# A change to a kernel

A Trainium2 kernel in raw Bass. Each change is traced through the code before it is run; then its result is given, and at the end why.

## The inputs

From the reference program:

~~~python
D_MODEL = 1024
BATCH = 1
SEQ = 256
DEPTH = 2
GRID_W = 64
Q_BLOCK = 128
HEAD_DIM = 64
ROPE_THETA = 10000.0
EPS = 1e-6
NEG_INF = -1e30
A_HEADS = 8
A_KV_HEADS = 2
B_HEADS = 8
B_BRANCHES = ((128, 1), (512, 4), (2048, 16))
NUM_BUCKETS = 32
REL_MAX_DISTANCE = 1024
C_HEADS = 16
C_Q_RANK = 256
C_KV_RANK = 128
C_NOPE_DIM = 64
C_ROPE_DIM = 32
C_V_DIM = 64
D_FF = 4 * D_MODEL
A_Q_W = A_HEADS * HEAD_DIM
A_KV_W = A_KV_HEADS * HEAD_DIM
B_W = B_HEADS * HEAD_DIM
AB_IN_W = A_Q_W + 2 * A_KV_W + 3 * B_W
AB_OUT_IN = A_Q_W + B_W
C_DOWN_W = C_Q_RANK + C_KV_RANK + C_ROPE_DIM
C_QK_DIM = C_NOPE_DIM + C_ROPE_DIM
C_OUT_IN = C_HEADS * C_V_DIM
N_EVEN = (DEPTH + 1) // 2
N_ODD = DEPTH // 2
N_MIXERS = 4
RMS_EPS = 1e-6
D_FF_2 = ((8 * D_MODEL // 3 + 255) // 256) * 256
DA_HEAD_DIM = 64
DA_HEADS = D_MODEL // (2 * DA_HEAD_DIM)
DA_QBLOCK = 128
RT_HEADS = 4
RT_KEY_DIM = D_MODEL // RT_HEADS
RT_VAL_DIM = 2 * RT_KEY_DIM
RT_CHUNK = 128
SG_WIDTH = 3 * D_MODEL
SG_GROUPS = 8
def setup_inputs(seed=0):
    out = dict(first_inputs(seed))
    for name, value in second_inputs(seed + 1).items():
        if name != "x":
            out[name + "_2"] = value
    return out
def setup_inputs(seed=0):
    import zlib
    import numpy as np
    out = dict(_drawn_inputs(seed))
    spreads = {}
    factors = {'norm_mix_g': 4.603,
     'a_q_norm_g': 8.0,
     'a_k_norm_g': 8.0,
     'c_q_norm_g': 8.0,
     'c_kv_norm_g': 4.633,
     'ffn1_norm_2': 3.913,
     'ffn2_norm_2': 5.488,
     'da_q_gain_2': 7.313,
     'da_k_gain_2': 7.709,
     'da_subln_2': 10.739,
     'rt_subln_2': 58.045}
    for name, (base, spread) in spreads.items():
        noise = np.random.default_rng([zlib.crc32(name.encode()), seed]).standard_normal(out[name].shape)
        drawn = base * np.exp(spread * noise) if base else spread * noise
        out[name] = __import__('jax').numpy.asarray(drawn.astype(out[name].dtype))
    for name, factor in factors.items():
        out[name] = (out[name] * factor).astype(out[name].dtype)
    return out
~~~

## The kernel

This version passes the check below. Parts that the changes do not touch are left out, as marked.

~~~python
from contextlib import ExitStack
import math
import numpy as np
import concourse.bass as bass
from concourse import mybir
F32 = mybir.dt.float32
F32R = mybir.dt.float32r
BF16 = mybir.dt.bfloat16
ALU = mybir.AluOpType
ACT = mybir.ActivationFunctionType
AX_X = mybir.AxisListType.X
P = 128
T = 256
TB = T // P
D = 1024
KC = D // P
SLAB = 2048
IN_W = SLAB // KC
OUT_K = SLAB // D
RAW = 6
SPLIT = 3
EPS = 1e-6
WARM = 9
FINAL_Q = 4
HD = 64
A_HEADS, B_HEADS, C_HEADS, DA_HEADS, RT_HEADS = 8, 8, 16, 8, 4
C_NOPE, C_ROPE, C_RANK = 64, 32, 256
C_QK = C_NOPE + C_ROPE
RT_DV = 512
D_FF = 4096
D_FF2 = 2816
NB = 32
BRANCHES = ((128, 1), (512, 4), (2048, 16))
LAM_INIT = 0.8 - 0.6 * math.exp(0.0)
REL = 512
WIN = 384
MLP_G = D_FF // IN_W
SWI_G = D_FF2 // IN_W
STAGES = [
    ("ab_in", 9), ("ab_out", 4), ("mlp0", 2 * MLP_G),
    ("c_in", 5), ("c_out", 4), ("mlp1", 2 * MLP_G),
    ("swi0", 3 * SWI_G), ("da_in", 12), ("da_out", 4), ("swi1", 3 * SWI_G),
    ("swi2", 3 * SWI_G), ("rt_in", 24), ("rt_out", 8), ("swi3", 3 * SWI_G),
]
FIRST = {}
_n = 0
for _name, _count in STAGES:
    FIRST[_name] = _n
    _n += _count
SLABS = _n
ROOT_NORMS = (0, 2, 5, 6, 7, 8, 9, 10)
STATS = {}
ROOTS = {}
_n = 0
_m = 0
for _s in range(11):
    STATS[_s] = _n
    ROOTS[_s] = _m
    _n += 3
    _m += _s in ROOT_NORMS
FED = {}
_n = 0
for _name, _count in STAGES:
    if _name[:3] in ("mlp", "swi"):
        FED[_name] = _n
        _n += MLP_G if _name[:3] == "mlp" else SWI_G
SUMS = {}
SIDES = {}
ACTED = {}
_n = 0
_k = 0
_m = 0
for _name, _count in STAGES:
    if _name[:3] in ("mlp", "swi"):
        SUMS[_name] = _n
        SIDES[_name] = _k
        ACTED[_name] = _m
        _n += MLP_G if _name[:3] == "mlp" else 3 * SWI_G
        _k += MLP_G if _name[:3] == "mlp" else 2 * SWI_G
        _m += 0 if _name[:3] == "mlp" else SWI_G
C_ID, C_ONES, C_BLK, C_ROTA, C_ROTC, C_FLIP = (k * P for k in range(6))
C_HOT = 6 * P
C_CNT = C_HOT + REL
C_TAB = C_CNT + REL
C_DEC = C_TAB + 4 * T + TB * T
C_ALL = C_DEC + RT_HEADS * TB * T
G_AQ, G_AK, G_CQ, G_CKV, G_DQ, G_DK, G_SUB, G_RT = 0, 1, 2, 4, 5, 6, 7, 8
G_ALL = G_RT + RT_HEADS * RT_DV // P
def after(static, i, step):
    return static if i is None else i * step + static
def program(nc, weights, x, gains, columns, consts, rel_bias, lam, rope_gain, scratch, out):
    with ExitStack() as ctx:
        def sb(name, shape, dt=F32):
            return ctx.enter_context(nc.sbuf_tensor(name, shape, dt))
        def sem(name):
            return ctx.enter_context(nc.semaphore(name))
        raw = sb("raw", [P, RAW, SLAB])
        whi = sb("whi", [P, SPLIT, SLAB], F32R)
# ... lines 99 to 106 stand in the diff
        big = sb("big", [P, 40 * T])
        gain = sb("gain", [P, D])
        mats = sb("mats", [P, 4 * P])
        tabs = sb("tabs", [P, 2048])
        cols = sb("cols", [P, G_ALL])
        first_in = sb("first_in", [P, KC + P])
        first_cols, ident = first_in[:, 0:KC], first_in[:, KC:KC + P]
        zero = sb("zero", [P, 512], BF16)
        eps = sb("eps", [P, 1])
        ssq = sb("ssq", [P, 3])
        final_ssq = sb("final_ssq", [P, 3])
        final_eps = sb("final_eps", [P, TB])
        final_std = sb("final_std", [P, TB])
        final_rstd = sb("final_rstd", [P, TB])
        table_sb = sb("table_sb", [P, 2])
        std8 = sb("std8", [P, 2, 8])
        rstd8 = sb("rstd8", [P, 2, 8])
        half_sum = sb("half_sum", [P, 1])
        mean_eps = sb("mean_eps", [P, 2, TB])
        scale_out = sb("scale_out", [P, 2, TB])
        eps_raw = sb("eps_raw", [P, TB])
        std = sb("std", [P, TB])
        rstd = sb("rstd", [P, TB])
        mx = sb("mx", [P, 4, TB])
        nmx = sb("nmx", [P, 4, TB])
        den = sb("den", [P, 4, TB])
        rden = sb("rden", [P, 4, TB])
        rlam = sb("rlam", [P, 2, TB])
        ls = sb("ls", [P, 8])
        ones, blk, rota, rotc = (mats[:, k * P:(k + 1) * P] for k in range(4))
        cosC, sinC = (tabs[:, k * T:(k + 1) * T] for k in (2, 3))
        lamb = tabs[:, 6 * T:7 * T]
        decay = tabs[:, 0:RT_HEADS * TB * T].rearrange("p (h n) -> p h n", h=RT_HEADS)
        ups = ctx.enter_context(nc.psum_tensor("ups", [P, 4, 512], F32))
        up = [ups[:, k, :] for k in range(4)]
        accs = ctx.enter_context(nc.psum_tensor("accs", [P, 4, 512], F32))
        raw_loaded = [sem(f"raw_loaded{k}") for k in range(RAW)]
        hi_ready = sem("hi_ready")
        lo_ready = sem("lo_ready")
        slab_used = sem("slab_used")
        x_loaded = [sem(f"x_loaded{t}") for t in range(TB)]
        gain_loaded = sem("gain_loaded")
        mats_loaded = sem("mats_loaded")
        tabs_loaded = sem("tabs_loaded")
        cols_loaded = sem("cols_loaded")
        lam_loaded = sem("lam_loaded")
        filled = sem("filled")
        acc_ready = sem("acc_ready")
        h_ready = sem("h_ready")
        sum_ready = sem("sum_ready")
        half_ready = sem("half_ready")
        std_ready = sem("std_ready")
        rstd_ready = sem("rstd_ready")
        xn_ready = sem("xn_ready")
        turned = sem("turned")
        xh_ready = sem("xh_ready")
        xl_ready = sem("xl_ready")
        out_stored = sem("out_stored")
        SEMS = {}
        def S(name):
            if name not in SEMS:
                SEMS[name] = sem(name)
            return SEMS[name]
        def W(part, n, k, lo, hi, width=IN_W):
            return part[:, n % SPLIT, k * width + lo:k * width + hi]
        def first_high(act, part):
            half = slice(part * SLAB // 2, (part + 1) * SLAB // 2)
            if part == 0:
                act.wait_ge(S("first_half"), 16)
            else:
                act.wait_ge(raw_loaded[0], 16)
            nc.scalar.copy(whi[:, 0, half], raw[:, 0, half]).then_inc(S("first_half") if part == 0 else hi_ready, 1)
        def first_low(dve, part):
            half = slice(part * SLAB // 2, (part + 1) * SLAB // 2)
            if part == 0:
                dve.wait_ge(S("first_half"), 17)
            else:
                dve.wait_ge(hi_ready, 1)
            nc.vector.tensor_tensor(wlo[:, 0, half], raw[:, 0, half], whi[:, 0, half].bitcast(F32),
                                    ALU.subtract).then_inc(S("first_half") if part == 0 else lo_ready, 1)
        def split_high(act, m, i=None):
            act.wait_ge(raw_loaded[m % RAW], after(16 * (m // RAW + 1), i, 16))
            if m >= SPLIT:
                act.wait_ge(slab_used, after(m - SPLIT + 1, i, RAW))
            nc.scalar.copy(whi[:, m % SPLIT, :], raw[:, m % RAW, :]).then_inc(hi_ready, 1)
        def split_low(dve, m, i=None):
            dve.wait_ge(hi_ready, after(m + 1, i, RAW))
            nc.vector.tensor_tensor(wlo[:, m % SPLIT, :], raw[:, m % RAW, :],
                                    whi[:, m % SPLIT, :].bitcast(F32),
                                    ALU.subtract).then_inc(lo_ready, 1)
        def three(out_ap, sh, sl, mh, ml, first, last):
            nc.tensor.matmul(out_ap, sh, mh, start=first, stop=False)
            nc.tensor.matmul(out_ap, sh, ml, start=False, stop=False)
            return nc.tensor.matmul(out_ap, sl, mh, start=False, stop=last)
        def project_features(n, bank, blocks=(0, 1)):
            for j in blocks:
                for k in range(KC):
                    mm = three(bank[:, j * T:(j + 1) * T],
                               W(whi, n, k, j * P, (j + 1) * P), W(wlo, n, k, j * P, (j + 1) * P),
                               xh[:, k, :], xl[:, k, :], k == 0, k == KC - 1)
            return mm
        def project_wide(n, banks, blocks=(0, 1)):
            for j in blocks:
                bank = banks[j]
                for k in range(KC):
# ... lines 212 to 219 stand in the diff
            return mm
        def project_tokens(n, bank, lo=0, hi=IN_W, blocks=range(TB)):
            w = hi - lo
            for t in blocks:
                for k in range(KC):
                    mm = three(bank[:, t * w:(t + 1) * w],
                               xh[:, k, t * P:(t + 1) * P], xl[:, k, t * P:(t + 1) * P],
                               W(whi, n, k, lo, hi), W(wlo, n, k, lo, hi), k == 0, k == KC - 1)
            return mm
        def project_out(n, fh, fl, first=False, last=False, blocks=range(TB), halves=range(2),
                        rows=range(OUT_K)):
            for t in blocks:
                for k in rows:
                    for half in halves:
                        sl = slice(half * 512, half * 512 + 512)
                        mm = three(accs[:, 2 * t + half, :],
                                   fh(k)[:, t * P:(t + 1) * P], fl(k)[:, t * P:(t + 1) * P],
                                   W(whi, n, k, sl.start, sl.stop, D),
                                   W(wlo, n, k, sl.start, sl.stop, D),
                                   first and k == 0, last and k == OUT_K - 1)
            return mm
        def last_slabs(pe, n, f0, f1, q, ready=None, between=None, begun=False):
            if not begun:
                pe.wait_ge(lo_ready, n + 1)
                project_out(n, *f0, blocks=(0,))
                if between:
                    between()
                project_out(n, *f0, blocks=(1,), halves=(0,))
            pe.wait_ge(lo_ready, n + 2)
            if ready:
                ready()
            project_out(n + 1, *f1, last=True, blocks=(0,)).then_inc(acc_ready, 1)
            project_out(n + 1, *f1, last=True, blocks=(1,), halves=(0,)).then_inc(acc_ready, 1)
            project_out(n, *f0, blocks=(1,), halves=(1,)).then_inc(slab_used, 1)
            if q is not None:
                turn_block(pe, q, 0)
                project_out(n + 1, *f1, last=True, blocks=(1,), halves=(1,), rows=(0,))
                turn_part(pe, q, 2)
                project_out(n + 1, *f1, last=True, blocks=(1,), halves=(1,), rows=(1,)).then_inc(slab_used, 1)
            else:
                project_out(n + 1, *f1, last=True, blocks=(1,), halves=(1,)).then_inc(slab_used, 1)
        def stay_warm(count):
            for _ in range(count):
                nc.tensor.matmul(up[3][:, :], zero[:, 0:P], zero[:, :], start=True, stop=True)
        def first_tokens(pe, n, q, bank):
            def part(t, first, low):
                for k in range(first, first + 4):
                    dst = bank[:, t * T:(t + 1) * T]
                    if low:
                        mm = nc.tensor.matmul(dst, xl[:, k, t * P:(t + 1) * P], W(whi, n, k, 0, T), start=False,
                                              stop=k == KC - 1)
                    else:
                        nc.tensor.matmul(dst, xh[:, k, t * P:(t + 1) * P], W(whi, n, k, 0, T), start=k == 0,
                                         stop=False)
                        nc.tensor.matmul(dst, xh[:, k, t * P:(t + 1) * P], W(wlo, n, k, 0, T), start=False,
                                         stop=False)
                return mm if low else None
            pe.wait_ge(lo_ready, n + 1)
            pe.wait_ge(xh_ready, 4 * q + 1)
            part(0, 0, False)
            pe.wait_ge(xl_ready, 4 * q + 1)
            part(0, 0, True)
            pe.wait_ge(xh_ready, 4 * q + 2)
            part(0, 4, False)
            pe.wait_ge(xl_ready, 4 * q + 2)
            part(0, 4, True)
            turn_part(pe, q, 3)
            pe.wait_ge(xh_ready, 4 * q + 3)
            part(1, 0, False)
            pe.wait_ge(xl_ready, 4 * q + 3)
            part(1, 0, True)
            pe.wait_ge(xh_ready, 4 * q + 4)
            part(1, 4, False)
            pe.wait_ge(xl_ready, 4 * q + 4)
            return part(1, 4, True)
        def first_block(pe, bank):
            def part(t, first, sides):
                for k in range(first, first + 4):
                    act, weight = (xl if sides == "lh" else xh), (wlo if sides == "hl" else whi)
                    mm = nc.tensor.matmul(bank[:, t * T:(t + 1) * T], act[:, k, t * P:(t + 1) * P],
                                          W(weight, 0, k, 0, T), start=k == 0 and sides == "hh",
                                          stop=k == KC - 1 and sides == "hl")
# ... lines 302 to 325 left out
        def second_slab(pe, n, bank):
            for t in range(TB):
                dst = bank[:, t * T:(t + 1) * T]
                pe.wait_ge(hi_ready, n + 1)
                for k in range(KC):
                    nc.tensor.matmul(dst, xh[:, k, t * P:(t + 1) * P], W(whi, n, k, 0, T), start=k == 0, stop=False)
                    nc.tensor.matmul(dst, xl[:, k, t * P:(t + 1) * P], W(whi, n, k, 0, T), start=False, stop=False)
                pe.wait_ge(lo_ready, n + 1)
                for k in range(KC):
                    mm = nc.tensor.matmul(dst, xh[:, k, t * P:(t + 1) * P], W(wlo, n, k, 0, T), start=False,
                                          stop=k == KC - 1)
            return mm
        def first_wide(pe, n, q):
            def part(first, low):
                for j in range(2):
                    bank = accs[:, j, 0:T]
                    for k in range(first, first + 4):
                        if low:
                            mm = nc.tensor.matmul(bank, W(whi, n, k, j * P, (j + 1) * P), xl[:, k, :],
                                                  start=False, stop=k == KC - 1)
                        else:
                            nc.tensor.matmul(bank, W(whi, n, k, j * P, (j + 1) * P), xh[:, k, :],
                                             start=k == 0, stop=False)
                            nc.tensor.matmul(bank, W(wlo, n, k, j * P, (j + 1) * P), xh[:, k, :],
# ... lines 350 to 404 left out
        def take_high(act, q, parts):
            for b in parts:
# ... lines 407 to 409 left out
                nc.scalar.copy(xh[:, c:c + 4, t * P:(t + 1) * P],
                               up[b][:, :].rearrange("p (c n) -> p c n", c=4)).then_inc(xh_ready, 1)
        def first_side(act, parts):
            for b in parts:
                t, c0 = b // 2, 4 * (b % 2)
                act.wait_ge(turned, b + 1)
                for c in range(4):
                    ins = nc.scalar.activation(xh[:, c0 + c, t * P:(t + 1) * P], up[b][:, c * P:(c + 1) * P],
                                               ACT.Copy, scale=first_cols[:, c0 + c:c0 + c + 1])
                ins.then_inc(xh_ready, 1)
        def first_rest(dve, parts):
            for b in parts:
                t, c0 = b // 2, 4 * (b % 2)
                dve.wait_ge(xh_ready, b + 1)
                for c in range(4):
                    side = xh[:, c0 + c, t * P:(t + 1) * P].bitcast(F32)
                    ins = nc.vector.scalar_tensor_tensor(xl[:, c0 + c, t * P:(t + 1) * P], up[b][:, c * P:(c + 1) * P],
# ... lines 427 to 517 left out
        def take_low(dve, q, parts):
            for b in parts:
# ... lines 520 to 522 left out
                nc.vector.tensor_tensor(xl[:, c:c + 4, t * P:(t + 1) * P],
                                        up[b][:, :].rearrange("p (c n) -> p c n", c=4),
                                        xh[:, c:c + 4, t * P:(t + 1) * P].bitcast(F32),
# ... lines 526 to 778 left out
        def ab_high(c):
            return hidh[:, c // 2, c % 2, :] if c < 6 else xh[:, c, :]
        def ab_low(c):
            return hidl[:, c // 2, c % 2, :] if c < 6 else xl[:, c, :]
# ... lines 783 to 911 left out
        def ab_scalar(act):
            def high(s):
# ... lines 914 to 958 left out
            high(2)
            v_copy(0, va, P)
            root(0)
            high(3)
            square(1)
            high(4)
# ... lines 965 to 968 left out
            high(5)
# ... lines 970 to 977 left out
            for c in range(1, 8):
# ... lines 979 to 990 left out
                high(5 + c)
# ... lines 992 to 995 left out
            high(13)
# ... lines 997 to 1131 left out
        def c_tensor(pe):
# ... lines 1133 to 1138 left out
            def queries(s, w, bank):
                for m in range(2):
                    j = 2 * w + m
                    for k in range(2):
                        mm = three(bank[:, m * T:(m + 1) * T],
                                   W(whi, n_c + s, k, j * P, (j + 1) * P, 768),
                                   W(wlo, n_c + s, k, j * P, (j + 1) * P, 768),
                                   cqh[:, k, :], cql[:, k, :], k == 0, k == 1)
                return mm
            def keys(w, bank):
                n = n_c + 3
                for m in range(2):
                    j = 2 * w + m
                    mm = three(bank[:, m * T:(m + 1) * T], whi[:, n % SPLIT, j * P:(j + 1) * P],
                               wlo[:, n % SPLIT, j * P:(j + 1) * P], ckh, ckl, True, True)
                return mm
            def vals(t, hf, bank):
                n = n_c + 3
                sl = slice(1024 + hf * 512, 1536 + hf * 512)
                return three(bank, ckh[:, t * P:(t + 1) * P], ckl[:, t * P:(t + 1) * P],
                             whi[:, n % SPLIT, sl], wlo[:, n % SPLIT, sl], True, True)
            def query_turn(s, bank):
                pe.wait_ge(S("c_taken"), (1, 7)[s])
                nc.tensor.matmul(bank, rotc, q_ropes, start=True, stop=True).then_inc(S("c_qrot"), 1)
# ... lines 1163 to 1291 left out
        def c_scalar(act):
# ... lines 1293 to 1300 left out
            def ropes(bank):
                nc.scalar.copy(q_ropes, bank).then_inc(S("c_taken"), 1)
            def heads(dst, first, bank):
                nc.scalar.copy(dst[:, first:first + 2, :], bank.rearrange("p (c n) -> p c n", c=2)
# ... lines 1305 to 1317 left out
            def o_high(c):
                act.wait_ge(S("att_o"), C_BASE + 2 * c + 2)
                nc.scalar.copy(xh[:, c, :], value_bank[:, 0:T]).then_inc(S("att_o_high"), 1)
# ... lines 1321 to 1408 left out
        def c_vector(dve):
            def query_rope(s, bank):
                dve.wait_ge(S("c_qrot"), s + 1)
                dve.wait_ge(S("c_qrope") if s else S("c_krope"), 1)
                turned_q = bank.rearrange("p (c n) -> p c n", c=2)
# ... lines 1414 to 1420 left out
            def v_copy(t, hf, bank):
                nc.vector.tensor_copy(vc[:, t, hf * 512:hf * 512 + 512], bank).then_inc(S("c_v"), 1)
# ... lines 1423 to 1437 left out
            def o_low(c):
                dve.wait_ge(S("att_o_high"), C_BASE // 2 + c + 1)
                nc.vector.tensor_tensor(xl[:, c, :], value_bank[:, 0:T], xh[:, c, :].bitcast(F32),
# ... lines 1441 to 1551 left out
        def o_turned_bank(r):
            return up[2] if r < PAIRS - 1 else up[0]
        def o_high_of(r):
            return hidh[:, r, :, :] if r < 3 else xh[:, 6:8, :]
        def o_low_of(r):
            return hidl[:, r, :, :] if r < 3 else xl[:, 6:8, :]
        def o_features(r):
            return (lambda k: o_high_of(r)[:, k, :]), (lambda k: o_low_of(r)[:, k, :])
        def da_tensor(pe):
            def qk_part(p, part, t):
# ... lines 1562 to 1569 left out
                for k in range(4):
                    mm = three(qk_rows(t), xh[:, 4 * part + k, t * P:(t + 1) * P],
                               xl[:, 4 * part + k, t * P:(t + 1) * P],
                               W(whi, n_d + s, k, 0, 512, 512), W(wlo, n_d + s, k, 0, 512, 512),
# ... lines 1574 to 1637 left out
            def turn_o(r):
# ... lines 1639 to 1643 left out
                for hd in range(2):
                    for t in range(TB):
                        mm = nc.tensor.transpose(o_turned_bank(r)[:, hd * T + t * P:hd * T + (t + 1) * P],
# ... lines 1647 to 1668 left out
                values(u)
                turn_prob(u + 1)
                v_part(p, 0)
                turn_qk("q", p)
                turn_qk("k", p)
                v_part(p, 1)
                values(u + 1)
                if p < PAIRS - 1:
                    scores(u + 2)
            pe.wait_ge(lo_ready, n_do + 1)
            pe.wait_ge(S("d_normed"), 2 * PAIRS)
            pe.wait_ge(S("d_taken"), 2 * PAIRS - 1)
            pe.wait_ge(S("d_o_low"), 1)
            project_out(n_do, *o_features(0), first=True, blocks=(1,), halves=(0,))
            scores(6)
            project_out(n_do, *o_features(0), first=True, blocks=(1,), halves=(1,))
            pe.wait_ge(S("d_v"), PAIRS)
            project_out(n_do, *o_features(0), first=True, blocks=(0,)).then_inc(slab_used, 1)
            scores(7)
            turn_o(2)
            pe.wait_ge(lo_ready, n_do + 2)
            pe.wait_ge(S("d_o_low"), 2)
            project_out(n_do + 1, *o_features(1), blocks=(0,))
            project_out(n_do + 1, *o_features(1), blocks=(1,), halves=(0,))
            turn_prob(6)
            turn_prob(7)
            project_out(n_do + 1, *o_features(1), blocks=(1,), halves=(1,)).then_inc(slab_used, 1)
            values(6)
            values(7)
            pe.wait_ge(S("d_o_low"), 3)
            last_slabs(pe, n_do + 2, o_features(2), o_features(3), 6, between=lambda: turn_o(3),
                       ready=lambda: pe.wait_ge(S("d_o_low"), 4))
        def da_scalar(act):
            def high(s):
                split_high(act, n_d + s)
            def v_copy(p):
                act.wait_ge(slab_used, n_d + 3 * p + 3)
                if p >= 2:
                    act.wait_ge(S("d_values"), 2 * (p - 1))
                act.wait_ge(rstd_ready, ROOTS[6] + 1)
                for t in range(TB):
                    ins = nc.scalar.activation(vd[:, p % 2, t, :], v_bank[:, t * T:(t + 1) * T], ACT.Copy,
                                               scale=rstd[:, t:t + 1])
                ins.then_inc(S("d_v"), 1)
            def square(p, t):
                if t == 0:
                    act.wait_ge(S("qk_first"), p + 1)
                else:
                    act.wait_ge(slab_used, n_d + 3 * p + 2)
                if p >= 1:
                    act.wait_ge(S("d_sums"), 2 * p + t - 1)
                nc.scalar.activation(sq_tok[:, t, :], qk_rows(t), ACT.Square).then_inc(S("d_sq"), 1)
            def root(p, t):
                act.wait_ge(S("d_sums"), 2 * p + t + 1)
                act.wait_ge(S("scale_ready"), SCALES.index("eps") + 1)
                nc.scalar.activation(std8[:, t, :], ssum8[:, t, :], ACT.Sqrt, bias=eps_raw[:, t:t + 1],
                                     scale=1.0 / HD).then_inc(S("d_std"), 1)
            def take(kind, p):
                act.wait_ge(S("d_qk_turned"), qk(kind, p) + 1)
                g = G_DQ if kind == "q" else G_DK
                nc.scalar.activation(qkd[kind][:, 2 * (p % 2):2 * (p % 2) + 2, :].rearrange("p c n -> p (c n)"),
                                     qk_bank[kind], ACT.Copy, scale=cols[:, g:g + 1]).then_inc(S("d_taken"), 1)
            def exps(u):
                act.wait_ge(S("d_neg_max"), u + 1)
                for m in range(2):
                    for b in range(TB):
                        piece = probd[:, u % 2, m, span(b)]
                        at = 2 * (u % 2) + m
                        nc.scalar.activation(piece, piece, ACT.Exp, bias=nmx[:, at, b:b + 1], scale=HD ** -0.5,
                                             accum_out=den[:, at, b:b + 1]).then_inc(S("d_exp"), 1)
            def prob_copy(u):
                act.wait_ge(S("d_prob_turned"), u + 1)
                if u >= 2:
                    act.wait_ge(S("d_values"), u - 1)
                nc.scalar.copy(turned_prob[:, u % 2, :], prob_bank(u)[:, 0:CAUSAL]).then_inc(S("d_prob_taken"), 1)
            def o_square(r):
                act.wait_ge(S("d_values"), 2 * r + 2)
                nc.scalar.activation(oq_tok, o_bank[:, :], ACT.Square).then_inc(S("d_o_sq"), 1)
            def o_root(r):
                act.wait_ge(S("d_o_mean"), r + 1)
# ... lines 1749 to 1755 stand in the diff
            high(3)
            square(0, 0)
            square(0, 1)
            root(0, 0)
            root(0, 1)
            high(4)
            take("q", 0)
            take("k", 0)
            for p in range(1, PAIRS):
                u, s = 2 * (p - 1), 3 * p
                if p >= 2:
                    o_square(p - 2)
                v_copy(p - 1)
                if p >= 2:
                    o_root(p - 2)
                bring_table(ACT.Exp)
                if p == 1:
                    lambda_scalar(act)
                exps(u)
                high(s + 2)
                if p >= 2:
                    o_high(p - 2)
                exps(u + 1)
                bring_table(ACT.Sqrt)
                prob_copy(u)
                square(p, 0)
                high(s + 3)
                square(p, 1)
                root(p, 0)
                root(p, 1)
                high(s + 4)
                take("q", p)
                take("k", p)
                prob_copy(u + 1)
            o_square(2)
            v_copy(3)
            o_root(2)
            bring_table(ACT.Exp)
            exps(6)
            high(14)
            o_high(2)
            exps(7)
            high(15)
            prob_copy(6)
            prob_copy(7)
            bring_table(ACT.Sqrt)
            o_square(3)
            o_root(3)
            o_high(3)
            high(16)
        def da_vector(dve):
            def low(s):
                split_low(dve, n_d + s)
            def sums(p, t):
                dve.wait_ge(S("d_sq"), 2 * p + t + 1)
                nc.vector.tensor_reduce(ssum8[:, t, :], sq_tok[:, t, :].rearrange("p (g n) -> p g n", n=HD),
                                        AX_X, ALU.add).then_inc(S("d_sums"), 1)
            def normed(p, t):
                dve.wait_ge(S("d_std"), 2 * p + t + 1)
                nc.vector.reciprocal(rstd8[:, t, :], std8[:, t, :]).then_inc(S("d_rstd"), 1)
                dve.wait_ge(S("d_rstd"), 2 * p + t + 1)
                if p >= 1:
                    dve.wait_ge(S("d_qk_turned"), 2 * p)
                dst = qk_tok[:, :, t * T:(t + 1) * T].rearrange("p r (g n) -> p r g n", n=HD)
                unit = qk_rows(t).rearrange("p (r g n) -> p r g n", r=2, n=HD)
                by = rstd8[:, t, :].rearrange("p (r g) -> p r g", r=2).unsqueeze(3).broadcast_to([P, 2, 4, HD])
                nc.vector.tensor_tensor(dst, unit, by, ALU.mult).then_inc(S("d_normed"), 1)
            def biased(u):
                dve.wait_ge(S("d_slope"), u + 1)
                if u >= 2:
                    dve.wait_ge(S("d_prob_turned"), u - 1)
                for m in range(2):
                    dve.wait_ge(S("d_scores"), 2 * u + m + 1)
                    for b in range(TB):
                        nc.vector.tensor_tensor_reduce(
                            probd[:, u % 2, m, span(b)], score_banks[m][:, span(b)], slope_dist[:, u % 2, span(b)],
                            1.0, -3.0e38, ALU.add, ALU.max, mx[:, 2 * (u % 2) + m, b:b + 1]
                        ).then_inc(S("d_biased"), 1)
                dve.wait_ge(S("d_biased"), 4 * (u + 1))
                at = slice(2 * (u % 2), 2 * (u % 2) + 2)
                nc.vector.tensor_scalar(nmx[:, at, :], mx[:, at, :], -(HD ** -0.5), None, ALU.mult
                                        ).then_inc(S("d_neg_max"), 1)
            def combined(u):
                at, r, hd = 2 * (u % 2), u // 2, u % 2
                dve.wait_ge(S("d_exp"), 4 * (u + 1))
                nc.vector.reciprocal(rden[:, u % 2, :], den[:, at + 1, :]).then_inc(S("d_rden"), 1)
                nc.vector.scalar_tensor_tensor(oeps[:, r % 2, :, hd], den[:, at, :], EPS, den[:, at, :],
                                               ALU.mult, ALU.mult).then_inc(S("d_oeps"), 1)
                dve.wait_ge(S("d_rden"), u + 1)
                nc.vector.scalar_tensor_tensor(rlam[:, u % 2, :], den[:, at, :], ls[:, 3:4], rden[:, u % 2, :],
                                               ALU.mult, ALU.mult).then_inc(S("d_rlam"), 1)
                dve.wait_ge(S("d_rlam"), u + 1)
                for b in range(TB):
                    first = probd[:, u % 2, 0, span(b)]
                    nc.vector.scalar_tensor_tensor(first, probd[:, u % 2, 1, span(b)], rlam[:, u % 2, b:b + 1],
                                                   first, ALU.mult, ALU.add).then_inc(S("d_probs"), 1)
            def o_mean(r):
                dve.wait_ge(S("d_o_sq"), r + 1)
                nc.vector.tensor_reduce(osum[:, :], oq_tok.rearrange("p (g n) -> p g n", n=P), AX_X, ALU.add
                                        ).then_inc(S("d_o_sum"), 1)
                dve.wait_ge(S("d_o_sum"), r + 1)
                dve.wait_ge(S("d_oeps"), 2 * r + 2)
                nc.vector.scalar_tensor_tensor(omean[:, :], osum[:, :], 1.0 / P,
                                               oeps[:, r % 2, :, :].rearrange("p t h -> p (t h)"),
                                               ALU.mult, ALU.add).then_inc(S("d_o_mean"), 1)
            def o_normed(r):
                dve.wait_ge(S("d_o_std"), r + 1)
                nc.vector.reciprocal(orstd[:, :], ostd[:, :]).then_inc(S("d_o_rstd"), 1)
                dve.wait_ge(S("d_o_rstd"), r + 1)
                if r >= 1:
                    dve.wait_ge(S("d_o_turned"), r)
                nc.vector.tensor_tensor(on_tok.rearrange("p (g n) -> p g n", n=P),
                                        o_bank[:, :].rearrange("p (g n) -> p g n", n=P),
                                        orstd[:, :].unsqueeze(2).broadcast_to([P, 4, P]),
# ... lines 1870 to 1878 stand in the diff
            dve.wait_ge(half_ready, STATS[6] + 3)
            nc.vector.tensor_scalar(eps_raw[:, :], mean_eps[:, 0, :], EPS, None, ALU.mult
                                    ).then_inc(S("scale_ready"), 1)
            lambda_sums(dve)
            low(3)
            sums(0, 0)
            sums(0, 1)
            normed(0, 0)
            normed(0, 1)
            low(4)
            for p in range(1, PAIRS):
                u, s = 2 * (p - 1), 3 * p
                if p >= 2:
                    o_mean(p - 2)
                biased(u)
                if p >= 2:
                    o_normed(p - 2)
                biased(u + 1)
                if p == 1:
                    lambda_vector(dve)
                combined(u)
                if p >= 2:
                    o_low(p - 2)
                low(s + 2)
                combined(u + 1)
                sums(p, 0)
                sums(p, 1)
                normed(p, 0)
                normed(p, 1)
                low(s + 3)
                low(s + 4)
            o_mean(2)
            o_normed(2)
            biased(6)
            combined(6)
            biased(7)
            o_low(2)
            combined(7)
            low(14)
            low(15)
            o_mean(3)
            o_normed(3)
            o_low(3)
        def lambda_scalar(act):
            act.wait_ge(S("lam_sums"), 2)
            nc.scalar.activation(ls[:, 2:4], ls[:, 0:2], ACT.Exp).then_inc(S("lam_exp"), 1)
        def lambda_sums(dve):
            dve.wait_ge(lam_loaded, 16)
            for k in range(2):
                nc.vector.tensor_tensor_reduce(sub_rstd[:, k * HD:(k + 1) * HD], lamb[:, 2 * k * HD:(2 * k + 1) * HD],
                                               lamb[:, (2 * k + 1) * HD:(2 * k + 2) * HD], 1.0, 0.0,
                                               ALU.mult, ALU.add, ls[:, k:k + 1]).then_inc(S("lam_sums"), 1)
            nc.vector.tensor_scalar(ls[:, 4:5], cols[:, G_SUB:G_SUB + 1], 1.0 - LAM_INIT, None,
                                    ALU.mult).then_inc(S("lam_step"), 1)
        def lambda_vector(dve):
            dve.wait_ge(S("lam_exp"), 1)
            nc.vector.tensor_tensor(ls[:, 5:6], ls[:, 3:4], ls[:, 2:3], ALU.subtract).then_inc(S("lam_step"), 1)
            dve.wait_ge(S("lam_step"), 2)
            nc.vector.tensor_scalar(ls[:, 3:4], ls[:, 5:6], -LAM_INIT, None, ALU.add).then_inc(S("lam_step"), 1)
            dve.wait_ge(S("lam_step"), 3)
        n_r = FIRST["rt_in"]
        n_ro = FIRST["rt_out"]
        RT_SLABS = 6
        q_rt, k_rt = big[:, 0:2 * T], big[:, 2 * T:4 * T]
        att_rt = hid
        def side_view(tile):
            return tile.rearrange("p (c n) -> p c n", c=2)
        v_rt, gate_rt = (big[:, at * T:(at + 8) * T].rearrange("p (s t n) -> p s t n", s=2, t=TB) for at in (4, 12))
        on_rt = big[:, 20 * T:36 * T].rearrange("p (u t n) -> p u t n", u=RT_HEADS, t=TB)
        rt_junk = xn[:, 0:4 * T].rearrange("p (t n) -> p t n", t=TB)
        rt_square = sb("rt_square", [P, TB])
        rt_sums = sb("rt_sums", [P, TB])
        RT_PAIRS = 2 * RT_HEADS
        def pair_of(j):
            first = 0 if j in (0, 1, 3) else 2
            return accs[:, first, :], accs[:, first + 1, :]
        def pair_sides(j):
            both = accs[:, 0:2, :] if j in (0, 1, 3) else accs[:, 2:4, :]
            return both[:, :, 0:T], both[:, :, T:2 * T]
        def rt_high(c):
            return hidh[:, (c % 14) // 2, c % 2, :] if c % 14 < 6 else xh[:, c - 6, :]
        def rt_low(c):
            return hidl[:, (c % 14) // 2, c % 2, :] if c % 14 < 6 else xl[:, c - 6, :]
# ... lines 1962 to 1965 left out
        def rt_tensor(pe):
# ... lines 1967 to 1975 left out
            def tokens_part(n, s, t, bank, rows):
                for k in rows:
                    mm = three(bank, xh[:, 4 * s + k, t * P:(t + 1) * P], xl[:, 4 * s + k, t * P:(t + 1) * P],
                               W(whi, n, k, 0, 512, 512), W(wlo, n, k, 0, 512, 512),
# ... lines 1980 to 2175 left out
        def features(c):
            return (lambda k: xh[:, c + k, :]), (lambda k: xl[:, c + k, :])
# ... lines 2178 to 2272 left out
        def _(act):
            act.dma_start(first_in[:, :], columns[:, G_ALL:G_ALL + KC + P]).then_inc(mats_loaded, 16)
# ... lines 2275 to 2401 left out
def in_slabs(w):
    n = w.shape[1] // IN_W
    return w.reshape(KC, P, n, IN_W).transpose(2, 1, 0, 3).reshape(n, P, SLAB)
def row_slabs(w):
    return w.reshape(2, KC // 2, P, 2 * IN_W).transpose(0, 2, 1, 3).reshape(2, P, SLAB)
# ... lines 2407 to 2417 left out
def pack(i):
# ... lines 2419 to 2466 left out
    columns = np.stack([twice(i["a_q_norm_g"][0]), twice(i["a_k_norm_g"][0])]
                       + list(i["c_q_norm_g"][0].reshape(2, P)) + [i["c_kv_norm_g"][0],
                       twice(i["da_q_gain_2"][0]), twice(i["da_k_gain_2"][0]), i["da_subln_2"][0]]
                       + list(i["rt_subln_2"][0].reshape(-1, P)) + list(i["norm_mix_g"][0].reshape(KC, P))
# ... lines 2471 to 2489 left out
~~~

## The check

Each version is built for the chip and then run in the instruction-level simulator with its race detector on. The run must end, and the outputs must be finite and agree with the reference within bounds. A version can fail by a data race, a semaphore race, a deadlock, NaN or inf, wrong values, a read of memory that it has not written, or a refusal by the build. The simulator fills memory that was never written with NaN and refuses most reads of bytes that still belong to an earlier tile.

## Change 1, to the kernel above

~~~diff
--- before.py
+++ after.py
@@ -99,8 +99,8 @@
         wlo = sb("wlo", [P, SPLIT, SLAB], F32R)
         h = sb("h", [P, TB, D])
         xn = sb("xn", [P, TB * D])
-        xhl = sb("xhl", [P, 2, KC, T], F32R)
-        xh, xl = xhl[:, 0, :, :], xhl[:, 1, :, :]
+        xhl = sb("xhl", [P, KC, 2, T], F32R)
+        xh, xl = xhl[:, :, 0, :], xhl[:, :, 1, :]
         hid = sb("hid", [P, 3, 2 * T])
         hidh = sb("hidh", [P, 3, 2, T], F32R)
         hidl = sb("hidl", [P, 3, 2, T], F32R)
@@ -212,8 +212,8 @@
                     if k:
                         nc.tensor.matmul(bank[:, 0:T], W(wlo, n, k, j * P, (j + 1) * P), xh[:, k, :],
                                          start=False, stop=False)
-                    mm = nc.tensor.matmul(bank, W(whi, n, k, j * P, (j + 1) * P), xhl[:, :, k, :],
-                                          start=k == 0, stop=k == KC - 1)
+                    mm = nc.tensor.matmul(bank, W(whi, n, k, j * P, (j + 1) * P),
+                                          xhl[:, k, :, :].rearrange("p a n -> p (a n)"), start=k == 0, stop=k == KC - 1)
                     if k == 0:
                         nc.tensor.matmul(bank[:, 0:T], W(wlo, n, k, j * P, (j + 1) * P), xh[:, k, :],
                                          start=False, stop=False)
@@ -1749,7 +1749,7 @@
                 nc.scalar.activation(ostd[:, :], omean[:, :], ACT.Sqrt).then_inc(S("d_o_std"), 1)
             def o_high(r):
                 act.wait_ge(S("d_o_turned"), r + 1)
-                nc.scalar.activation(o_high_of(r).rearrange("p c n -> p (c n)"), o_turned_bank(r)[:, :],
+                nc.scalar.activation(o_high_of(r), o_turned_bank(r)[:, :].rearrange("p (c n) -> p c n", c=2),
                                      ACT.Copy, scale=ls[:, 4:5]).then_inc(S("d_o_high"), 1)
             high(2)
             raw_root_scalar(act, 6)
@@ -1870,9 +1870,8 @@
                                         ALU.mult).then_inc(S("d_o_normed"), 1)
             def o_low(r):
                 dve.wait_ge(S("d_o_high"), r + 1)
-                high = o_high_of(r).rearrange("p c n -> p (c n)")
-                nc.vector.scalar_tensor_tensor(o_low_of(r).rearrange("p c n -> p (c n)"),
-                                               o_turned_bank(r)[:, :], ls[:, 4:5], high.bitcast(F32),
+                nc.vector.scalar_tensor_tensor(o_low_of(r), o_turned_bank(r)[:, :].rearrange("p (c n) -> p c n", c=2),
+                                               ls[:, 4:5], o_high_of(r).bitcast(F32),
                                                ALU.mult, ALU.subtract).then_inc(S("d_o_low"), 1)
             low(2)
             raw_root(dve, 6)
~~~

### Trace

1. The diff in order.
- Hunk 1: `xhl` goes from `[P, 2, KC, T]` to `[P, KC, 2, T]`. `xh` and `xl` become its index-0 and index-1 slices of the third dimension.
- Hunk 2: in `project_wide`, the moving operand `xhl[:, :, k, :]` becomes `xhl[:, k, :, :]` flattened to `p (a n)`.
- Hunk 3: in `da_scalar`, `o_high` drops the flattening of its output and splits the PSUM bank as `p (c n) -> p c n`, c=2.
- Hunk 4: in `da_vector`, `o_low` does the same for its output, `in0` and `in1`. The local `high` goes.
No semaphore, wait, PSUM bank or count changes.

2. Size and addresses. The old tile held 2·8·256 = 4096 elements per partition, and the new one holds 8·2·256 = 4096. That is 16 KiB either way, so no other tensor moves for lack of space. Element `xh[p, k, n]` was at k·256+n and is now at k·512+n. `xl[p, k, n]` was at 2048+k·256+n and is now at k·512+256+n. For k=0 the two occupy 0..255 and 256..511; for k=3, 1536..1791 and 1792..2047; for k=7, 3584..3839 and 3840..4095. No two indices share an element, and the last is 4095, inside the tile. Both views still have shape `[P, 8, 256]`, so any index by `[:, k, a:b]` keeps its meaning.

3. `project_wide`, hunk 2. Does the flattened operand still put the high product in columns 0..255 and the low product in 256..511? `xhl[:, k, :, :]` has steps 256 and 1 with counts 2 and 256. Since 256·1 equals the outer step, the flattening is a real merge into 512 contiguous elements. For k=0 it is elements 0..511: xh[0], then xl[0]. For k=3 it is 1536..2047, and for k=7 3584..4095. The old operand also ran a=0 then a=1, so the same 512 values arrive in the same order. The `wlo` matmul into `bank[:, 0:T]` still takes `xh[:, k, :]`, which is 256 unit-step elements. `start=k == 0` still sits on the full-bank matmul, which is issued first at k=0, so the written bits are cleared in the same place as before. The output is 512 fp32, one bank, which the Trainium skill's PSUM page gives as the limit per matmul. The values and their accumulation order are unchanged.

4. Single-block users. `first_tokens`, `second_slab` and `project_tokens` take `xh[:, k, t * P:(t + 1) * P]` as stationary: 128 elements of unit step at k·512+t·128. `project_features` and `first_wide` take `xh[:, k, :]` and `xl[:, k, :]` as moving, 256 of unit step. `ab_high`, `rt_high(c)` with `xh[:, c - 6, :]`, and `features(c)` with `xh[:, c + k, :]` each yield one `[P, 256]` row. The `c_scalar` copy writes `xh[:, c, :]` from `value_bank[:, 0:T]`, and the `c_vector` `tensor_tensor` writes `xl[:, c, :]` from `value_bank[:, 0:T]` and `xh[:, c, :]`. All are 2-D with unit inner step, so none depends on the step between k blocks.

5. Multi-block users. `take_high` writes `xh[:, c:c + 4, t * P:(t + 1) * P]` from `up[b][:, :].rearrange("p (c n) -> p c n", c=4)`. The output steps go from (256, 1) to (512, 1), with counts 4 and 128. It was already three-dimensional and not mergeable, because 128 is less than 256. `take_low` is the same for `xl`, and reads `xh[...]` through `.bitcast(F32)`, whose element size is unchanged. Is any printed expression left that merges several k blocks of `xh` or `xl`? The candidate is `xh[:, 6:8, :]` in `o_high_of(3)`, with steps 512 and 1 and counts 2 and 256. `p c n -> p (c n)` is no longer one step there. Its two flattening users are exactly those altered by hunks 3 and 4, and `o_features` indexes `[:, k, :]`. The omitted lines cannot be checked for another such merge.

6. `o_high`, hunk 3. For r=0, 1, 2 the output is `hidh[:, r, :, :]`, `[P, 2, 256]` and contiguous. For r=3 it is `xh[:, 6:8, :]`, elements 3072..3327 and 3584..3839. The input is `o_turned_bank(r)[:, :]`: `up[2]` for r<3 and `up[0]` for r=3, 512 columns split into 2 by 256. `turn_o` writes head `hd` at `hd * T + t * P`, so c equals hd and n equals t·128 plus the column, as in the flat form. ScalarE reads PSUM and writes SBUF, and `ls[:, 4:5]` remains a per-partition scale. Input and output shapes are equal at every r.

7. `o_low`, hunk 4. Output `o_low_of(r)`, PSUM `in0` and SBUF `in1` `o_high_of(r).bitcast(F32)` all have shape `[P, 2, 256]`. Only one tensor input is in PSUM, as the PSUM page requires. The pointer scalar is still `ls[:, 4:5]`. For r=3, `in1` reads 3072..3327 and 3584..3839, exactly what `o_high(3)` wrote, after `dve.wait_ge(S("d_o_high"), r + 1)`, value 4. The output lands in 3328..3583 and 3840..4095, disjoint from `in1`. `first_rest` applies the same kind of bitcast to an `xh` slice.

8. Does interleaving create a new overlap between engines? ScalarE may write `xh` for one part while VectorE writes `xl` for another, and their address ranges now interleave. A test by outermost bounds would see them cross. The bytes themselves stay disjoint by step 2. Moreover, the unchanged `first_tokens` lets TensorE read t=0 blocks after `pe.wait_ge(xh_ready, 4 * q + 1)`, while ScalarE may still be writing the t=1 blocks of the same k range. Those ranges also interleaved under the old layout, so the check has already met such pairs. True overlaps, such as a rewrite of `xh[:, 6:8, :]` at r=3 against earlier projections, name the same logical elements as before and keep the same waits: `S("d_o_turned")` at 4, then `S("d_o_low")` at 4 in `ready`.

9. Uninitialised reads: the full 512 columns at each k in `project_wide` consist of xh[k] and xl[k], the same two rows as before, so every element read keeps its writer.

10. Weighing. The layout is a permutation of one tile, the fused operand becomes contiguous in the same order, and the printed flattenings that would break are rewritten with matching shapes. The riskiest new access is the r=3 write to `xh[:, 6:8, :]` with a gap between blocks, closed by `nc.scalar.activation(o_high_of(r), o_turned_bank(r)[:, :].rearrange("p (c n) -> p c n", c=2)`. What remains is a flattening in an omitted line, which the build would probably refuse. The forecast is that the version passes.

Verdict before the run: it passes the check (chance of passing: 91 in 100).

### Result

The version passed the check. It also gave the right result on a Trainium2 chip.

## Why change 1 passed

A near version was refused by the build:

~~~text
ValueError: Grouped output dimensions ["c", "n"] are not adjacent in the input
  line 2272, in program: @block.scalar
  line 2292, in _: da_scalar(act)
  line 1804, in da_scalar: o_high(3)
  line 1752, in o_high: nc.scalar.activation(o_high_of(r).rearrange("p c n -> p (c n)"), o_turned_bank(r)[:, :],
~~~

From that version to this one:

~~~diff
--- before.py
+++ after.py
@@ -213,6 +213,6 @@
                         nc.tensor.matmul(bank[:, 0:T], W(wlo, n, k, j * P, (j + 1) * P), xh[:, k, :],
                                          start=False, stop=False)
-                    mm = nc.tensor.matmul(bank, W(whi, n, k, j * P, (j + 1) * P), xhl[:, k, :, :].rearrange("p a n -> p (a n)"),
-                                          start=k == 0, stop=k == KC - 1)
+                    mm = nc.tensor.matmul(bank, W(whi, n, k, j * P, (j + 1) * P),
+                                          xhl[:, k, :, :].rearrange("p a n -> p (a n)"), start=k == 0, stop=k == KC - 1)
                     if k == 0:
                         nc.tensor.matmul(bank[:, 0:T], W(wlo, n, k, j * P, (j + 1) * P), xh[:, k, :],
@@ -1750,5 +1750,5 @@
             def o_high(r):
                 act.wait_ge(S("d_o_turned"), r + 1)
-                nc.scalar.activation(o_high_of(r).rearrange("p c n -> p (c n)"), o_turned_bank(r)[:, :],
+                nc.scalar.activation(o_high_of(r), o_turned_bank(r)[:, :].rearrange("p (c n) -> p c n", c=2),
                                      ACT.Copy, scale=ls[:, 4:5]).then_inc(S("d_o_high"), 1)
             high(2)
@@ -1871,7 +1871,6 @@
             def o_low(r):
                 dve.wait_ge(S("d_o_high"), r + 1)
-                high = o_high_of(r).rearrange("p c n -> p (c n)")
-                nc.vector.scalar_tensor_tensor(o_low_of(r).rearrange("p c n -> p (c n)"),
-                                               o_turned_bank(r)[:, :], ls[:, 4:5], high.bitcast(F32),
+                nc.vector.scalar_tensor_tensor(o_low_of(r), o_turned_bank(r)[:, :].rearrange("p (c n) -> p c n", c=2),
+                                               ls[:, 4:5], o_high_of(r).bitcast(F32),
                                                ALU.mult, ALU.subtract).then_inc(S("d_o_low"), 1)
             low(2)
~~~

The change swaps the `KC` and hi/lo dimensions of `xhl`, so consecutive k blocks of `xh` now lie 512 elements apart while each holds 256. Any expression that merges `c` and `n` over several k blocks has lost its single step. The place that could break most easily is r=3 in `da_scalar` and `da_vector`, where `o_high_of` and `o_low_of` return `xh[:, 6:8, :]` and `xl[:, 6:8, :]`.

The version keeps this right by passing `o_high_of(r)` unflattened and splitting the PSUM bank instead: `o_turned_bank(r)[:, :].rearrange("p (c n) -> p c n", c=2)`. Both sides are then `[P, 2, 256]`, and column c·256+n still goes to block c.

The near version kept `o_high_of(r).rearrange("p c n -> p (c n)")`. Its message names that line, reached from `o_high(3)`: `Grouped output dimensions ["c", "n"] are not adjacent in the input`. For r<3 the operand is the contiguous `hidh[:, r, :, :]`, so only the fourth call trips. The same flattening in its `o_low` was not reached, and would likely be refused too (not run). The deciding rule, that grouped dimensions must be adjacent, comes from the message.

The merge in `project_wide` is legal: `xhl[:, k, :, :]` has steps 256 and 1 with counts 2 and 256.

The trace in hindsight. The forecast was right. Steps 5 and 6 decided it: step 5 found that `xh[:, 6:8, :]` has steps 512 and 1 with count 256, so it no longer merges, and tied this to the two flattening users that hunks 3 and 4 rewrite. The near version's message confirms it at `o_high(3)`. Recounted: `xh[:, 6:8, :]` is 3072..3327 and 3584..3839, the `xl` pair 3328..3583 and 3840..4095, and the tile 4096 elements. Steps 5 and 10 left open a flattening in an omitted line; the finished build settles that none is refused. The run also settles step 8's doubt about interleaved ranges for the race detector, and the correct result on the chip agrees.

To carry over. When a tile's dimensions are reordered so that two views interleave, check every rearrange that groups dimensions of those views, including those reached through helpers that return a different tile for one index, such as r=3 here.
